# A change to a kernel

A Trainium2 kernel in Tile for eight cores. Each change is traced through the code before it is run; then its result is given, and at the end why.

## The inputs

From the reference program:

~~~python
D_MODEL = 1024
BATCH = 1
SEQ = 512
DEPTH = 1
PLE_DIM = 256
D_CONV = 512
CONV_A_WIDTH = 3
N_HEADS = 4
HEAD_K = 128
HEAD_V = 128
D_DN_K = N_HEADS * HEAD_K
D_DN_V = N_HEADS * HEAD_V
CONV_DN_WIDTH = 3
CHUNK = 64
D_FF = 4 * D_MODEL
EPS = 1e-6
SPLITS = (D_CONV, D_CONV, D_CONV, 2 * D_DN_K + D_DN_V, D_DN_V,
          N_HEADS, N_HEADS, N_HEADS, N_HEADS, D_MODEL, D_MODEL)
D_IN_PROJ = sum(SPLITS)
kernel_name = "hybrid_gated_conv_deltanet_encoder_block"
_drawn_inputs = setup_float32
def setup_float32(seed: int = 0) -> dict:
    key = jax.random.key(0)
    ks = jax.random.split(key, 24)
    L = DEPTH
    f32 = jnp.float32
    def dense(k, fan_in, fan_out):
        return jax.random.normal(k, (L, fan_in, fan_out), f32) * fan_in ** -0.5
    def gain(k, n):
        return 1.0 + 0.02 * jax.random.normal(k, (L, n), f32)
    a_log_f = jnp.log(jax.random.uniform(ks[5], (L, N_HEADS), f32, 1.0, 16.0))
    a_log_b = jnp.log(jax.random.uniform(ks[6], (L, N_HEADS), f32, 1.0, 16.0))
    def dt_bias(k):
        u = jax.random.uniform(k, (L, N_HEADS), f32)
        dt = jnp.exp(u * (jnp.log(0.1) - jnp.log(0.001)) + jnp.log(0.001))
        return dt + jnp.log(-jnp.expm1(-dt))
    return {
        "x": jax.random.normal(ks[0], (BATCH, SEQ, D_MODEL), f32),
        "p": jax.random.normal(ks[1], (DEPTH, BATCH, SEQ, PLE_DIM), f32),
        "g_mix": gain(ks[2], D_MODEL),
        "w_in": dense(ks[3], D_MODEL, D_IN_PROJ),
        "conv_a": jax.random.normal(ks[4], (L, CONV_A_WIDTH, D_CONV), f32) * CONV_A_WIDTH ** -0.5,
        "conv_qkv": jax.random.normal(ks[7], (L, CONV_DN_WIDTH, 2 * D_DN_K + D_DN_V), f32) * CONV_DN_WIDTH ** -0.5,
        "a_log_f": a_log_f,
        "a_log_b": a_log_b,
        "dt_bias_f": dt_bias(ks[8]),
        "dt_bias_b": dt_bias(ks[9]),
        "g_dn_norm": gain(ks[10], HEAD_V),
        "w_a_out": dense(ks[11], D_CONV, D_MODEL),
        "w_dn_out": dense(ks[12], D_DN_V, D_MODEL),
        "w_o": dense(ks[13], D_MODEL, D_MODEL),
        "g_ffn": gain(ks[14], D_MODEL),
        "w_ff1": dense(ks[15], D_MODEL, D_FF),
        "w_ff2": dense(ks[16], D_FF, D_MODEL),
        "g_ple": gain(ks[17], D_MODEL),
        "w_ple_gate": dense(ks[18], D_MODEL, D_MODEL),
        "w_ple_proj": dense(ks[19], PLE_DIM, D_MODEL),
        "g_final": 1.0 + 0.02 * jax.random.normal(ks[20], (D_MODEL,), f32),
    }
def setup_float32(seed=0):
    import zlib
    import numpy as np
    out = dict(_drawn_inputs(seed))
    spreads = {}
    factors = {'g_mix': 2.929,
     'a_log_f': 24.317,
     'g_dn_norm': 35.199,
     'g_ffn': 13.674,
     'g_ple': 200.0,
     'g_final': 25.949,
     'dt_bias_f': 51.32,
     'w_ple_gate': 24.48,
     'p': 8.0,
     'w_ple_proj': 8.0}
    for name, (base, spread) in spreads.items():
        noise = np.random.default_rng([zlib.crc32(name.encode()), seed]).standard_normal(out[name].shape)
        drawn = base * np.exp(spread * noise) if base else spread * noise
        out[name] = __import__('jax').numpy.asarray(drawn.astype(out[name].dtype))
    for name, factor in factors.items():
        out[name] = (out[name] * factor).astype(out[name].dtype)
    return out
def setup_inputs():
    return {k: jnp.asarray(v).astype(jnp.bfloat16) for k, v in setup_float32(0).items()}
~~~

## The kernel

This version passes the check below. Parts that the changes do not touch are left out, as marked.

~~~python
import numpy as np
import ml_dtypes
import concourse.bass as bass
import concourse.tile as tile
from concourse import mybir
BF = mybir.dt.bfloat16
F32 = mybir.dt.float32
F16 = mybir.dt.float16
SYNC = mybir.DependencyInfo(mybir.DependencyClass.Sync, mybir.DependencyReason.DATA)
NOSYNC = mybir.DependencyInfo(mybir.DependencyClass.NoSync, mybir.DependencyReason.DATA)
ACT = mybir.ActivationFunctionType
ALU = mybir.AluOpType
GROUPS = [list(range(8))]
EPS = 1e-6
def input_shard_spec():
    eight = ("core_a", "core_b", "hbm")
    return {
        "w_ff1": (None, None, eight),
        "w_ff2": (None, eight, None),
    }
def _tables():
    i = np.arange(128)
    j_, i_ = np.meshgrid(i, i, indexing="ij")
    ident = (j_ == i_).astype(np.float32)
# ... lines 25 to 28 left out
        same = (j_ // (2 * b)) == (i_ // (2 * b))
        masks.append((same & ((j_ // b) % 2 == 0) & ((i_ // b) % 2 == 1)).astype(np.float32))
    fold = ((j_ % 64) == (i_ % 64)).astype(np.float32)
    low = (j_ > i_).astype(np.float32)
# ... lines 33 to 35 left out
def kernel(tc, ins, outs):
# ... lines 37 to 40 left out
    t_bf = nc.inline_tensor(tab_bf, name="tab_bf")
    w_in = ins["w_in"][0].rearrange("(k p) c -> p k c", p=128)
    from contextlib import ExitStack
    with ExitStack() as es:
        sb = es.enter_context(tc.sbuf_pool(name="sb", bufs=1))
        pp = es.enter_context(tc.psum_pool(name="pp", bufs=1))
        def T(name, shape, dt=BF):
            return sb.tile(shape, dt, name=name)
        def TT(name, shape, dt, tag, bufs):
            return sb.tile(shape, dt, name=name, tag=tag, bufs=bufs)
        def PS(shape, dt=F32, tag="ps"):
            return pp.tile(shape, dt, name=tag, tag=tag, bufs={"ps": 3, "pq": 3, "pf": 2}[tag])
        H_PIECES = 4
        F_PIECES = ((0, 1), (2, 3), (4, 5), (6,), (7,))
        rec_e = T("rec_e", [128, 8, 6, 32])
# ... lines 56 to 60 left out
        cc = es.enter_context(tc.collective(replica_groups=GROUPS, shared_outs=shared, sems=len(shared)))
# ... lines 62 to 64 left out
        def table(name, after=()):
            p = nc.scalar.preload_act_table_set(name)
            for a in after:
                tc.add_manual_dep(p.ins, a.ins.name, NOSYNC, reason="table order")
            def use(a):
                tc.add_manual_dep(a.ins, p.ins.name, NOSYNC, reason="table order")
                return a
            return use
        with tc.manual_schedule(engines={mybir.EngineType.SP}):
# ... lines 74 to 84 left out
            ps_w = PS([128, 512], tag="pq")
            def keep_warm(n, width):
                for _ in range(n):
                    nc.tensor.matmul(ps_w[:, 0:width], lhsT=warm[:, 0:128], rhs=warm[:, 0:width], start=True, stop=True)
            keep_warm(10, 512)
            tab_ln = table("natural_log_exp_and_others")
            x_all = TT("x_all", [128, 4, 1024], BF, "s_x", 1)
            x_sb = [x_all[:, n, :] for n in range(4)]
            for n in range(4):
# ... lines 94 to 109 left out
            for i, (nm, off) in enumerate((("k", 2048), ("q", 1536), ("v", 2560))):
                wq[nm] = w_qkv[:, i]
                nc.sync.dma_start(out=wq[nm], in_=w_in[:, :, bass.ds(off + hd * 128, 128)])
                if i == 0:
                    nc.scalar.dma_start(out=w_ab[:], in_=w_in[:, :, 3584:3600])
                    nc.scalar.dma_start(out=cb[:], in_=t_bf[:])
            for i, (nm, off) in enumerate((("b", 0), ("x", 1024), ("c", 512), ("z", 3072))):
                wq[nm] = w_bxcz[:, i]
                nc.sync.dma_start(out=wq[nm], in_=w_in[:, :, bass.ds(off + hd * 128, 128)])
# ... lines 119 to 123 left out
            w_a = T("w_a", [128, 4, 1024])
            nc.sync.dma_start(out=w_a[:], in_=ins["w_a_out"][0].rearrange("(k p) c -> p k c", p=128))
            w_d = T("w_d", [128, 4, 1024])
            nc.sync.dma_start(out=w_d[:], in_=ins["w_dn_out"][0].rearrange("(k p) c -> p k c", p=128))
            x_own = T("x_own", [64, 1024])
            p_own = T("p_own", [64, 256])
# ... lines 130 to 139 left out
        ident = cp[:, 0, :]
        perm = T("perm", [128, 128])
        nc.vector.tensor_copy(perm[:], cp[:, bass.ds(dr, 1), :].rearrange("p o c -> p (o c)"))
        incl, low = cb[:, 0, :], cb[:, 1, :]
# ... lines 144 to 152 left out
        xT = TT("xT", [128, 8, 512], BF, "s_xT", 1)
        ssq = T("ssq", [128, 4], F32)
        lnx = T("lnx", [128, 4], F32)
        rx = T("rx", [128, 4], F32)
        rx_row = T("rx_row", [128, 512], F32)
        rx_loc = T("rx_loc", [128, 4], F32)
        gm = T("gm", [128, 8], F32)
        ps = PS([128, 8], BF)
        nc.tensor.transpose(ps[:], rows0[:], ident[0:8, 0:8])
        nc.vector.tensor_copy(gm[:], ps[:])
        ps = PS([128, 36], BF)
# ... lines 164 to 171 left out
        diag = T("diag", [128, 4, 3, 128], F16)
        for j in range(3):
            nc.vector.tensor_scalar(out=diag[:, 1, j, :], in0=ident, scalar1=taps[:, j, 1:2], scalar2=None, op0=ALU.mult)
        def stat(n):
            junk = TT(f"junk{n}", [128, 1024], BF, "f2k", 6)
            if n % 2 == 0:
                nc.scalar.activation(junk[:], x_sb[n], ACT.Square, accum_out=ssq[:, n:n + 1])
            else:
                nc.vector.scalar_tensor_tensor(out=junk[:], in0=x_sb[n], scalar=1.0, in1=x_sb[n],
                                               op0=ALU.mult, op1=ALU.mult, accum_out=ssq[:, n:n + 1])
        def transposes(hf):
            for k in range(8):
                ps = PS([128, 256], BF, tag=("ps", "pf")[k % 2])
                for n in range(2):
                    nc.tensor.transpose(ps[:, 128 * n:128 * n + 128], x_sb[2 * hf + n][:, 128 * k:128 * k + 128], perm[:])
                keep_warm(1, 256)
                dst = xT[:, k, 256 * hf:256 * hf + 256]
                if k % 2 == 0:
                    nc.scalar.activation(dst, ps[:], ACT.Copy, scale=gm[:, k:k + 1])
                else:
                    nc.vector.tensor_scalar(out=dst, in0=ps[:], scalar1=gm[:, k:k + 1], scalar2=None, op0=ALU.mult)
        def split(name, src, n):
            hi = T(name + "_hi", [128, n])
            nc.vector.tensor_copy(hi[:], src)
            lo = T(name + "_lo", [128, n])
            nc.vector.tensor_tensor(lo[:], src, hi[:], ALU.subtract)
            return hi, lo
        def rows_of(ps, parts, n0, n1, rhs):
            for n in range(n0, n1):
                for i, p in enumerate(parts):
                    nc.tensor.matmul(ps[:, 128 * (n - n0):128 * (n - n0) + 128], lhsT=p[:, n - n0:n - n0 + 1].to_broadcast([128, 128]),
                                     rhs=rhs, start=(i == 0), stop=(i == 1))
        ln_exp = []
        ps_l = PS([128, 4], tag="pq")
        def rstd(hf):
            hs = slice(2 * hf, 2 * hf + 2)
            tab_ln(nc.scalar.activation(lnx[:, hs], ssq[:, hs], ACT.Ln, scale=1.0 / 1024, bias=eps_t[:]))
            ln_exp.append(tab_ln(nc.scalar.activation(rx[:, hs], lnx[:, hs], ACT.Exp, scale=-0.5)))
            parts = split(f"rx{hf}", rx[:, hs], 2)
            ps = PS([128, 256], tag="pq")
            rows_of(ps, parts, 2 * hf, 2 * hf + 2, perm[:])
            nc.scalar.activation(rx_row[:, 256 * hf:256 * hf + 256], ps[:], ACT.Copy)
            for i, p in enumerate(parts):
                nc.tensor.matmul(ps_l[:, hs], lhsT=perm[:], rhs=p[:], start=(i == 0), stop=(i == 1))
        stat(0)
        transposes(0)
        stat(1)
        rstd(0)
        transposes(1)
        stat(2)
        stat(3)
        rstd(1)
        nc.vector.tensor_copy(rx_loc[:], ps_l[:])
        ps = PS([128, 16], tag="pq")
# ... lines 226 to 232 left out
        dtb = sc2[:, 1:2]
        tab_sp = table("softplus", ln_exp)
        def proj(w, lo, hi, tag):
            ps = PS([128, hi - lo], tag=tag)
            for k in range(8):
                nc.tensor.matmul(ps[:], lhsT=w[:, k, :], rhs=xT[:, k, lo:hi], start=(k == 0), stop=(k == 7))
            return ps
        act = {}
        exp_tanh = []
        def qkv(nm, t, tag, halves):
            ps = proj(wq[nm], 0, 512, tag)
            pre = T(f"pre_{nm}", [128, 514], F16)
            nc.gpsimd.memset(pre[:, 0:1], 0.0)
            nc.gpsimd.memset(pre[:, 513:514], 0.0)
            o = T(f"act_{nm}", [128, 512], F16)
            act[nm] = o
            cuts = ((0, 257), (257, 512)) if halves else ((0, 512),)
            for lo, hi in cuts:
                nc.vector.tensor_tensor(pre[:, 1 + lo:1 + hi], ps[:, lo:hi], rx_row[:, lo:hi], ALU.mult)
            cuts = ((0, 256), (256, 512)) if halves else ((0, 512),)
            for lo, hi in cuts:
                pc2 = PS([128, hi - lo], tag=tag)
                for j in range(3):
                    nc.tensor.matmul(pc2[:], lhsT=diag[:, t, j, :], rhs=pre[:, lo + j:hi + j], start=(j == 0), stop=(j == 2))
                th = TT(f"th_{nm}", [128, hi - lo], F32, "th_k" if halves else "f2k", 2 if halves else 6)
                exp_tanh.append(tab_exp(nc.scalar.activation(th[:], pc2[:], ACT.Tanh)))
                nc.vector.scalar_tensor_tensor(out=o[:, lo:hi], in0=th[:], scalar=1.0, in1=pc2[:], op0=ALU.add, op1=ALU.mult)
        ps_ab = PS([128, 4, 16], tag="pq")
# ... lines 261 to 264 left out
        ab = T("ab", [128, 4, 2], F32)
        nc.vector.tensor_tensor(ab[:], ps_ab[:, :, bass.ds(4 * dr + hd, 2, 8)],
                                rx_loc[:].unsqueeze(2).to_broadcast([128, 4, 2]), ALU.mult)
        sp_in = T("sp_in", [128, 8], F32)
        nc.vector.tensor_scalar(out=sp_in[:, 0:4], in0=ab[:, :, 1], scalar1=dtb, scalar2=None, op0=ALU.add)
        nc.vector.tensor_scalar(out=sp_in[:, 4:8], in0=ab[:, :, 0], scalar1=-1.0, scalar2=None, op0=ALU.mult)
        sp = T("sp", [128, 8], F32)
        tab_exp = table("exp_and_others", [tab_sp(nc.scalar.activation(sp[:], sp_in[:], ACT.Softplus))])
        gneg = T("gneg", [128, 4], F32)
# ... lines 274 to 278 left out
        g_parts = split("gneg", gneg[:], 4)
        gneg_f = (T("gneg_hf", [128, 4], F32), T("gneg_lf", [128, 4], F32))
        nc.vector.tensor_copy(gneg_f[0][:], g_parts[0][:])
        nc.vector.tensor_tensor(gneg_f[1][:], gneg[:], gneg_f[0][:], ALU.subtract)
        g_low = [TT(f"g_low{i}", [128, 4, 128], BF, "g_low", 2) for i in range(2)]
        ps_s = PS([128, 4, 128], tag="pq")
        for n in range(4):
            for i in range(2):
                nc.vector.tensor_scalar(out=g_low[i][:, n, :], in0=low, scalar1=gneg_f[i][:, n:n + 1], scalar2=None, op0=ALU.mult)
# ... lines 288 to 296 left out
        NT = T("NT", [128, 4, 128], F16)
        nm_all = TT("nm_all", [128, 7, 4, 128], F16, "big", 1)
        nm = [nm_all[:, l] for l in range(7)]
        P, X = [None, None], [None, None]
# ... lines 301 to 331 left out
        def lower(l):
            for g in range(2):
                ps = PS([128, 2, 128])
                for n in range(2):
                    nc.tensor.matmul(ps[:, n, :], lhsT=nm[l][:, 2 * g + n, :], rhs=X[g][:, n, :], start=True, stop=True)
                Y[g] = TT(f"Y{l}{g}", [128, 2, 128], F16, f"Y{g}", 2)
                nc.scalar.activation(Y[g][:], ps[:], ACT.Copy)
        Y = [None, None]
        lower(1)
        for l in range(1, 7):
            Yl = list(Y)
            if l < 6:
                for g in range(2):
                    ps = PS([128, 2, 128])
                    for n in range(2):
                        if g == 0:
                            nc.tensor.matmul(ps[:, n, :], lhsT=ident, rhs=X[g][:, n, :], start=True, stop=False)
                        nc.tensor.matmul(ps[:, n, :], lhsT=P[g][:, n, :], rhs=Yl[g][:, n, :], start=(g == 1), stop=True)
# ... lines 350 to 355 left out
                lower(l + 1)
            for g in range(2):
                ps = PS([128, 2, 128])
                for n in range(2):
                    nc.tensor.matmul(ps[:, n, :], lhsT=Yl[g][:, n, :], rhs=P[g][:, n, :], start=True, stop=True)
# ... lines 361 to 366 left out
        ps = PS([128, 12], tag="pq")
# ... lines 368 to 381 left out
        ps = PS([128, 4, 128], tag="pq")
# ... lines 383 to 385 left out
        ps = PS([128, 4, 128], tag="pq")
# ... lines 387 to 390 left out
        qkv("q", 0, "pq", False)
# ... lines 392 to 394 left out
        ps = PS([128, 512], tag="pq")
# ... lines 396 to 402 left out
        ps = PS([128, 512], tag="pq")
# ... lines 404 to 410 left out
        ps = PS([128, 4], tag="pq")
# ... lines 412 to 417 left out
        ps = PS([128, 512], tag="pq")
# ... lines 419 to 421 left out
        UW = T("UW", [128, 4, 256])
# ... lines 423 to 429 left out
        MT = T("MT", [128, 2, 128])
# ... lines 431 to 435 left out
        S = []
        for n in range(3):
# ... lines 438 to 442 left out
            nc.scalar.activation(s_[:], ps[:], ACT.Copy)
            S.append(s_)
        ps = PS([128, 3, 128], tag="pq")
# ... lines 446 to 460 left out
        inc = cc.remote_dma_broadcast_einops(rec_o[:], snd_o[:], remote_sem=cc.sems[1], rearrange="R p S c -> S p R c")
        cc.wait_inc(cc.sems[1], inc, acquire=[rec_o[:]])
        snd_e = T("snd_e", [128, 8, 6, 32])
        def slot(m):
            return snd_e[:, :, m, :]
        def v32(ap):
            return ap.rearrange("p (j c) -> p j c", c=32)
        def TE(name, n, dt=F32):
            return TT(name, [128, n], dt, "te", 6)
        ps = PS([128, 64], BF, tag="pf")
        nc.tensor.transpose(ps[:], rows[:], ident[0:64, 0:64])
        pc = T("pc", [128, 64], F32)
        nc.vector.tensor_copy(pc[:], ps[:])
        g_ffn, g_ple, g_dn = pc[:, 32:40], pc[:, 40:48], pc[:, 48:49]
        tapa = T("tapa", [128, 24], F32)
        nc.vector.tensor_copy(tapa[:, 0:12], pc[:, 0:12])
        nc.vector.tensor_copy(tapa[:, 12:24].rearrange("p (j h) -> p j h", h=4), pc[:, 0:12].rearrange("p (j h) -> p j h", h=4)[:, ::-1, :])
        taps_a = T("taps_a", [128, 3], F32)
        nc.vector.tensor_copy(taps_a[:], tapa[:, bass.ds(dr * 12 + hd, 3, 4)])
        for j in range(3):
            nc.gpsimd.tensor_scalar(diag[:, 3, j, :], ident, taps_a[:, j:j + 1], None, op0=ALU.mult)
        ps_b = proj(wq["b"], 0, 257, "pf")
        bsb = TE("bsb", 257)
        nc.vector.tensor_tensor(bsb[:], ps_b[:], rx_row[:, 0:257], ALU.mult)
        ps_x = proj(wq["x"], 0, 257, "pf")
        xsb = TE("xsb", 257)
        nc.vector.tensor_tensor(xsb[:], ps_x[:], rx_row[:, 0:257], ALU.mult)
        bx = T("bx", [128, 258])
        nc.gpsimd.memset(bx[:, 0:1], 0.0)
        nc.gpsimd.tensor_tensor(bx[:, 1:258], bsb[:], xsb[:], ALU.mult)
        ps_c = proj(wq["c"], 0, 256, "pf")
        csb = TE("csb", 256)
        nc.vector.tensor_tensor(csb[:], ps_c[:], rx_row[:, 0:256], ALU.mult)
        ps = PS([128, 256], tag="pf")
        for j in range(3):
            nc.tensor.matmul(ps[:], lhsT=diag[:, 3, j, :], rhs=bx[:, j:j + 256], start=(j == 0), stop=(j == 2))
        nc.vector.tensor_tensor(slot(0), v32(ps[:]), v32(csb[:]), ALU.mult)
        ps_z = proj(wq["z"], 0, 256, "pf")
        zh = TE("zh", 256)
        nc.vector.scalar_tensor_tensor(out=zh[:], in0=ps_z[:], scalar=0.5, in1=rx_row[:, 0:256], op0=ALU.mult, op1=ALU.mult)
        zt = TE("zt", 256)
        exp_tanh.append(tab_exp(nc.scalar.activation(zt[:], zh[:], ACT.Tanh)))
        nc.vector.scalar_tensor_tensor(out=slot(1), in0=v32(zt[:]), scalar=1.0, in1=v32(zh[:]), op0=ALU.add, op1=ALU.mult)
        for i, (nm_, c) in enumerate((("ga", 0), ("ga", 1), ("gd", 0), ("gd", 1))):
            ps = proj(wg[nm_][:, :, 128 * c:128 * c + 128], 0, 256, "pf")
            gh = TE(f"gh{i}", 256)
            nc.vector.tensor_tensor(gh[:], ps[:], rx_row[:, 0:256], ALU.mult)
            gt = TE(f"gt{i}", 256)
            exp_tanh.append(tab_exp(nc.scalar.activation(gt[:], gh[:], ACT.Tanh, scale=0.5)))
            nc.gpsimd.tensor_scalar(slot(2 + i), v32(gt[:]), 0.5, 0.5, op0=ALU.mult, op1=ALU.add)
        inc = cc.remote_dma_broadcast_einops(rec_e[:], snd_e[:], remote_sem=cc.sems[0], rearrange="R p S m c -> S p R m c")
        cc.wait_inc(cc.sems[0], inc, acquire=[rec_e[:]])
        def unpack(name, m, eng):
            t = T(name, [128, 4, 64])
            eng(t[:, :, 0:32], rec_e[:, 0:8:2, m, :])
            eng(t[:, :, 32:64], rec_e[:, 1:8:2, m, ::-1])
            return t
        def act_copy(o, i):
            nc.scalar.activation(o, i, ACT.Copy)
        zg = T("zg", [128, 4, 64])
        nc.vector.tensor_scalar(out=zg[:, :, 0:32], in0=rec_e[:, 0:8:2, 1, :], scalar1=g_dn, scalar2=None, op0=ALU.mult)
        got_e = nc.vector.tensor_scalar(out=zg[:, :, 32:64], in0=rec_e[:, 1:8:2, 1, ::-1], scalar1=g_dn, scalar2=None, op0=ALU.mult)
# ... lines 523 to 525 left out
        def load_after(tile_, src, dep):
            d = nc.sync.dma_start(out=tile_[:], in_=src.rearrange("(k p) c -> p k c", p=128))
            tc.add_manual_dep(d.ins, dep.ins.name, SYNC, reason="keep the queues free for the exchange")
# ... lines 529 to 534 left out
        ps = PS([128, 256])
        nc.tensor.matmul(ps[:], lhsT=ones_b[:], rhs=osq[:], start=True, stop=True)
        lno = TT("lno", [128, 256], F32, "te", 6)
        tab_ln2(nc.scalar.activation(lno[:], ps[:], ACT.Ln, scale=1.0 / 128, bias=eps_t[:]))
        ro = TT("ro", [128, 256], F32, "te", 6)
        tab_th = table("exp_and_others", [tab_ln2(nc.scalar.activation(ro[:], lno[:], ACT.Exp, scale=-0.5))])
        oz = TT("oz", [128, 4, 64], F32, "te", 6)
# ... lines 542 to 569 left out
        h1 = T("h1", [128, 8, 64], F32)
        hsq = T("hsq", [128, 8, 2, 64])
        for g in range(H_PIECES):
# ... lines 573 to 583 left out
            inc = cc.remote_dma_broadcast_einops(rec_h[g][:], s[:], remote_sem=sem_h[g], repeat="R p k c -> S p R k c")
            cc.wait_inc(sem_h[g], inc, acquire=[rec_h[g][:]])
        ps_f = [PS([128, 512], tag=("ps", "ps", "ps", "pq")[m]) for m in range(4)]
        for g in range(H_PIECES):
# ... lines 588 to 592 left out
        w_2 = TT("w_2", [128, 4, 1024], BF, "s_x", 1)
        load_after(w_2, ins["w_ff2"][0], last_h)
        w_gt = []
        for i, tag in enumerate(("s_xT", "s_g")):
            t = TT(f"w_g{i}", [128, 4, 1024], BF, tag, 1)
            load_after(t, ins["w_ple_gate"][0, 512 * i:512 * i + 512], last_h)
            w_gt.append(t)
        fa = TT("fa", [128, 4, 512], BF, "big", 1)
        for m in range(4):
            for c in range(2):
                cs = slice(256 * c, 256 * c + 256)
                r = TT(f"fr{m}", [128, 256], F32, "te", 6)
                nc.scalar.activation(r[:], ps_f[m][:, cs], ACT.Relu)
                nc.vector.tensor_tensor(fa[:, m, cs], r[:], r[:], ALU.mult)
        ps = PS([128, 65], tag="pf")
# ... lines 608 to 620 left out
        ps = PS([128, 2, 64], BF, tag="pf")
# ... lines 622 to 624 left out
        ps = PS([128, 512], tag="pf")
# ... lines 626 to 630 left out
        tail = es.enter_context(tc.manual_schedule(engines={mybir.EngineType.PE}))
# ... lines 632 to 637 left out
        for d, m in order:
# ... lines 639 to 641 left out
            if m == 3:
# ... lines 643 to 648 left out
                if j == len(F_PIECES[i]) - 1:
                    inc = cc.remote_dma_broadcast_einops(rec_f[i][:], snd_f[i][:], remote_sem=sem_f[i], rearrange="R p S k c -> S p R k c")
                    cc.wait_inc(sem_f[i], inc, acquire=[rec_f[i][:]])
        h2f = T("h2f", [128, 8, 64], F32)
        h2g = T("h2g", [128, 8, 64])
# ... lines 654 to 657 left out
        ps_m = PS([128, 1], tag="pf")
        def reduce(i):
            pcs = F_PIECES[i]
            n = len(pcs)
            ks = slice(pcs[0], pcs[-1] + 1)
            ps = PS([128, n, 64])
            nc.tensor.matmul(ps[:], lhsT=ident, rhs=h1r[:, ks], start=True, stop=False)
            for r in range(8):
                nc.tensor.matmul(ps[:], lhsT=ident, rhs=rec_f[i][:, r], start=False, stop=(r == 7))
            nc.scalar.activation(h2f[:, ks], ps[:], ACT.Copy)
            nc.vector.tensor_tensor(h2g[:, ks], h2f[:, ks], g_ple[:, ks].unsqueeze(2).to_broadcast([128, n, 64]), ALU.mult)
            nc.scalar.activation(h2s2[:, ks], h2f[:, ks].unsqueeze(2).to_broadcast([128, n, 2, 64]), ACT.Square)
            nc.vector.tensor_copy(h2b[:, ks], h2f[:, ks])
        def gate(i):
            for k in F_PIECES[i]:
                for c in range(2):
                    nc.tensor.matmul(ps_g[64 * c:64 * c + 64, :], lhsT=h2g[:, k, :], rhs=w_gt[k // 4][:, k % 4, 512 * c:512 * c + 512],
                                     start=(k == 0), stop=(k == 7))
        def square_sum(i):
            for k in F_PIECES[i]:
                nc.tensor.matmul(ps_m[:], lhsT=h2s2[:, k].rearrange("p a c -> p (a c)"), rhs=ones_b[:, 0:1], start=(k == 0), stop=(k == 7))
        def residual(i):
            for k in F_PIECES[i]:
                c = k // 4
                nc.tensor.matmul(ps_h[64 * c:64 * c + 64, 128 * (k % 4):128 * (k % 4) + 128], lhsT=h2b[:, k, :], rhs=ident, start=True, stop=True)
# ... lines 683 to 698 left out
        gate(4)
        square_sum(4)
# ... lines 701 to 717 left out
        ps = PS([128, 2])
# ... lines 719 to 726 left out
        for c in range(2):
            cs = slice(256 * c, 256 * c + 256)
            nc.vector.scalar_tensor_tensor(out=yo[:, c, :], in0=h3[:, cs], scalar=rs3[:], in1=gf[:, cs], op0=ALU.mult, op1=ALU.mult)
            inc = cc.remote_dma_broadcast_einops(rec_y[c][:], yo[:, c, :], remote_sem=sem_y[c], repeat="R p c -> S p R c")
            cc.wait_inc(sem_y[c], inc, acquire=[rec_y[c][:]])
        for c in range(2):
            for h in range(2):
# ... lines 734 to 743 left out
~~~

## The check

Each version is built for the chip and then run in the instruction-level simulator with its race detector on. The run must end, and the outputs must be finite and agree with the reference within bounds. A version can fail by a data race, a semaphore race, a deadlock, NaN or inf, wrong values, a read of memory that it has not written, or a refusal by the build. The simulator fills memory that was never written with NaN and refuses most reads of bytes that still belong to an earlier tile. Tile gives a tile its slot at its first write; tiles of one tag take their slots in the order in which the code first writes them, while other ready work may be reordered; a deadlock over slots is found when the kernel is built. The race detector takes semaphore waits and drains, with what follows from them, as order. Queue order serves between TensorE's matmuls and transposes, except in the row-tile case below; on another engine it does not order a compute instruction's write after an earlier compute instruction's read, whatever the distance. It also counts as data races, when nothing orders them, two engines on one PSUM bank and 32-partition quadrant, reads included; two matmuls from different row tiles of one tiling mode into one bank and quadrant; and two Pool instructions in which different Q7 cores both read or both write the same 16 partitions, the cores being counted from each operand's start partition. A wait on an engine's compute instruction covers its earlier compute instructions. Most reads of SBUF or PSUM bytes last written under another tensor's name are refused, padding included.

## Change 1, to the kernel above

~~~diff
--- before.py
+++ after.py
@@ -49,7 +49,7 @@
         def TT(name, shape, dt, tag, bufs):
             return sb.tile(shape, dt, name=name, tag=tag, bufs=bufs)
         def PS(shape, dt=F32, tag="ps"):
-            return pp.tile(shape, dt, name=tag, tag=tag, bufs={"ps": 3, "pq": 3, "pf": 2}[tag])
+            return pp.tile(shape, dt, name=tag, tag=tag, bufs={"ps": 4, "pq": 2, "pf": 2}[tag])
         H_PIECES = 4
         F_PIECES = ((0, 1), (2, 3), (4, 5), (6,), (7,))
         rec_e = T("rec_e", [128, 8, 6, 32])
@@ -89,6 +89,7 @@
             keep_warm(10, 512)
             tab_ln = table("natural_log_exp_and_others")
             x_all = TT("x_all", [128, 4, 1024], BF, "s_x", 1)
+            xn = TT("xn", [128, 4, 1024], F16, "s_xn", 1)
             x_sb = [x_all[:, n, :] for n in range(4)]
             for n in range(4):
                 blk = n + dr * (3 - 2 * n)
@@ -111,8 +112,8 @@
                 wq[nm] = w_qkv[:, i]
                 nc.sync.dma_start(out=wq[nm], in_=w_in[:, :, bass.ds(off + hd * 128, 128)])
                 if i == 0:
-                    nc.scalar.dma_start(out=w_ab[:], in_=w_in[:, :, 3584:3600])
-                    nc.scalar.dma_start(out=cb[:], in_=t_bf[:])
+                    nc.sync.dma_start(out=w_ab[:], in_=w_in[:, :, 3584:3600])
+                    nc.sync.dma_start(out=cb[:], in_=t_bf[:])
             for i, (nm, off) in enumerate((("b", 0), ("x", 1024), ("c", 512), ("z", 3072))):
                 wq[nm] = w_bxcz[:, i]
                 nc.sync.dma_start(out=wq[nm], in_=w_in[:, :, bass.ds(off + hd * 128, 128)])
@@ -138,7 +139,7 @@
             w_o = T("w_o", [128, 8, 1024])
             nc.sync.dma_start(out=w_o[:], in_=ins["w_o"][0].rearrange("(k p) c -> p k c", p=128))
         ident = cp[:, 0, :]
-        perm = T("perm", [128, 128])
+        perm = T("perm", [128, 128], F16)
         nc.vector.tensor_copy(perm[:], cp[:, bass.ds(dr, 1), :].rearrange("p o c -> p (o c)"))
         incl, low = cb[:, 0, :], cb[:, 1, :]
         fold_f = T("fold_f", [128, 128], F32)
@@ -150,12 +151,10 @@
         nc.vector.memset(half[:, 4:8], -0.5)
         eps_t = T("eps_t", [128, 1], F32)
         nc.vector.memset(eps_t[:], EPS)
-        xT = TT("xT", [128, 8, 512], BF, "s_xT", 1)
+        xT = TT("xT", [128, 8, 512], F16, "s_xT", 1)
         ssq = T("ssq", [128, 4], F32)
         lnx = T("lnx", [128, 4], F32)
         rx = T("rx", [128, 4], F32)
-        rx_row = T("rx_row", [128, 512], F32)
-        rx_loc = T("rx_loc", [128, 4], F32)
         gm = T("gm", [128, 8], F32)
         ps = PS([128, 8], BF)
         nc.tensor.transpose(ps[:], rows0[:], ident[0:8, 0:8])
@@ -181,9 +180,9 @@
                                                op0=ALU.mult, op1=ALU.mult, accum_out=ssq[:, n:n + 1])
         def transposes(hf):
             for k in range(8):
-                ps = PS([128, 256], BF, tag=("ps", "pf")[k % 2])
+                ps = PS([128, 256], F16, tag=("ps", "pf")[k % 2])
                 for n in range(2):
-                    nc.tensor.transpose(ps[:, 128 * n:128 * n + 128], x_sb[2 * hf + n][:, 128 * k:128 * k + 128], perm[:])
+                    nc.tensor.transpose(ps[:, 128 * n:128 * n + 128], xn[:, 2 * hf + n, 128 * k:128 * k + 128], perm[:])
                 keep_warm(1, 256)
                 dst = xT[:, k, 256 * hf:256 * hf + 256]
                 if k % 2 == 0:
@@ -202,26 +201,20 @@
                     nc.tensor.matmul(ps[:, 128 * (n - n0):128 * (n - n0) + 128], lhsT=p[:, n - n0:n - n0 + 1].to_broadcast([128, 128]),
                                      rhs=rhs, start=(i == 0), stop=(i == 1))
         ln_exp = []
-        ps_l = PS([128, 4], tag="pq")
-        def rstd(hf):
+        def normalize(hf):
             hs = slice(2 * hf, 2 * hf + 2)
             tab_ln(nc.scalar.activation(lnx[:, hs], ssq[:, hs], ACT.Ln, scale=1.0 / 1024, bias=eps_t[:]))
             ln_exp.append(tab_ln(nc.scalar.activation(rx[:, hs], lnx[:, hs], ACT.Exp, scale=-0.5)))
-            parts = split(f"rx{hf}", rx[:, hs], 2)
-            ps = PS([128, 256], tag="pq")
-            rows_of(ps, parts, 2 * hf, 2 * hf + 2, perm[:])
-            nc.scalar.activation(rx_row[:, 256 * hf:256 * hf + 256], ps[:], ACT.Copy)
-            for i, p in enumerate(parts):
-                nc.tensor.matmul(ps_l[:, hs], lhsT=perm[:], rhs=p[:], start=(i == 0), stop=(i == 1))
+            for n in (2 * hf, 2 * hf + 1):
+                nc.vector.tensor_scalar(out=xn[:, n, :], in0=x_sb[n], scalar1=rx[:, n:n + 1], scalar2=None, op0=ALU.mult)
         stat(0)
-        transposes(0)
         stat(1)
-        rstd(0)
-        transposes(1)
+        normalize(0)
         stat(2)
         stat(3)
-        rstd(1)
-        nc.vector.tensor_copy(rx_loc[:], ps_l[:])
+        normalize(1)
+        transposes(0)
+        transposes(1)
         ps = PS([128, 16], tag="pq")
         nc.tensor.matmul(ps[:], lhsT=ones_b[0:1, :], rhs=sc_row[:], start=True, stop=True)
         sc_all = T("sc_all", [128, 16], F32)
@@ -240,16 +233,18 @@
         act = {}
         exp_tanh = []
         def qkv(nm, t, tag, halves):
-            ps = proj(wq[nm], 0, 512, tag)
             pre = T(f"pre_{nm}", [128, 514], F16)
             nc.gpsimd.memset(pre[:, 0:1], 0.0)
             nc.gpsimd.memset(pre[:, 513:514], 0.0)
             o = T(f"act_{nm}", [128, 512], F16)
             act[nm] = o
-            cuts = ((0, 257), (257, 512)) if halves else ((0, 512),)
+            cuts = ((0, 256), (256, 512)) if halves else ((0, 512),)
             for lo, hi in cuts:
-                nc.vector.tensor_tensor(pre[:, 1 + lo:1 + hi], ps[:, lo:hi], rx_row[:, lo:hi], ALU.mult)
-            cuts = ((0, 256), (256, 512)) if halves else ((0, 512),)
+                ps = proj(wq[nm], lo, hi, tag)
+                if lo == 0:
+                    nc.scalar.activation(pre[:, 1 + lo:1 + hi], ps[:], ACT.Copy)
+                else:
+                    nc.vector.tensor_copy(pre[:, 1 + lo:1 + hi], ps[:])
             for lo, hi in cuts:
                 pc2 = PS([128, hi - lo], tag=tag)
                 for j in range(3):
@@ -262,14 +257,13 @@
             for k in range(8):
                 nc.tensor.matmul(ps_ab[:, n, :], lhsT=xT[:, k, 128 * n:128 * n + 128], rhs=w_ab[:, k, :],
                                  start=(k == 0), stop=(k == 7))
-        ab = T("ab", [128, 4, 2], F32)
-        nc.vector.tensor_tensor(ab[:], ps_ab[:, :, bass.ds(4 * dr + hd, 2, 8)],
-                                rx_loc[:].unsqueeze(2).to_broadcast([128, 4, 2]), ALU.mult)
-        sp_in = T("sp_in", [128, 8], F32)
-        nc.vector.tensor_scalar(out=sp_in[:, 0:4], in0=ab[:, :, 1], scalar1=dtb, scalar2=None, op0=ALU.add)
-        nc.vector.tensor_scalar(out=sp_in[:, 4:8], in0=ab[:, :, 0], scalar1=-1.0, scalar2=None, op0=ALU.mult)
+        sp_in = T("sp_in", [128, 2, 4], F32)
+        nc.vector.tensor_scalar(out=sp_in[:, 0], in0=ps_ab[:, :, bass.ds(4 * dr + hd + 8, 1)].rearrange("p n o -> p (n o)"),
+                                scalar1=dtb, scalar2=None, op0=ALU.add)
+        nc.vector.tensor_scalar(out=sp_in[:, 1], in0=ps_ab[:, :, bass.ds(4 * dr + hd, 1)].rearrange("p n o -> p (n o)"),
+                                scalar1=-1.0, scalar2=None, op0=ALU.mult)
         sp = T("sp", [128, 8], F32)
-        tab_exp = table("exp_and_others", [tab_sp(nc.scalar.activation(sp[:], sp_in[:], ACT.Softplus))])
+        tab_exp = table("exp_and_others", [tab_sp(nc.scalar.activation(sp[:], sp_in[:].rearrange("p a n -> p (a n)"), ACT.Softplus))])
         gneg = T("gneg", [128, 4], F32)
         nc.vector.tensor_scalar(out=gneg[:], in0=sp[:, 0:4], scalar1=nega[:], scalar2=-1.0, op0=ALU.mult, op1=ALU.mult)
         beta = T("beta", [128, 4], F32)
@@ -277,14 +271,13 @@
         nbeta = T("nbeta", [128, 4], F32)
         nc.vector.tensor_scalar(out=nbeta[:], in0=beta[:], scalar1=-1.0, scalar2=None, op0=ALU.mult)
         g_parts = split("gneg", gneg[:], 4)
-        gneg_f = (T("gneg_hf", [128, 4], F32), T("gneg_lf", [128, 4], F32))
-        nc.vector.tensor_copy(gneg_f[0][:], g_parts[0][:])
-        nc.vector.tensor_tensor(gneg_f[1][:], gneg[:], gneg_f[0][:], ALU.subtract)
         g_low = [TT(f"g_low{i}", [128, 4, 128], BF, "g_low", 2) for i in range(2)]
         ps_s = PS([128, 4, 128], tag="pq")
+        for i in range(2):
+            nc.vector.tensor_tensor(g_low[i][:], low.unsqueeze(1).to_broadcast([128, 4, 128]),
+                                    g_parts[i][:].unsqueeze(2).to_broadcast([128, 4, 128]), ALU.mult)
         for n in range(4):
             for i in range(2):
-                nc.vector.tensor_scalar(out=g_low[i][:, n, :], in0=low, scalar1=gneg_f[i][:, n:n + 1], scalar2=None, op0=ALU.mult)
                 nc.tensor.matmul(ps_s[:, n, :], lhsT=g_low[i][:, n, :], rhs=incl, start=(i == 0), stop=(i == 1))
         e_all = T("e_all", [128, 4, 128], BF)
         exp_tanh.append(tab_exp(nc.scalar.activation(e_all[:], ps_s[:], ACT.Exp)))
@@ -329,35 +322,31 @@
                 nc.tensor.matmul(ps[:, n, :], lhsT=P[g][:, n, :], rhs=ident, start=True, stop=True)
             X[g] = TT(f"X0{g}", [128, 2, 128], F16, f"X{g}", 2)
             nc.scalar.activation(X[g][:], ps[:], ACT.Copy)
-        def lower(l):
+        for l in range(1, 7):
+            Y = [None, None]
             for g in range(2):
                 ps = PS([128, 2, 128])
                 for n in range(2):
                     nc.tensor.matmul(ps[:, n, :], lhsT=nm[l][:, 2 * g + n, :], rhs=X[g][:, n, :], start=True, stop=True)
                 Y[g] = TT(f"Y{l}{g}", [128, 2, 128], F16, f"Y{g}", 2)
                 nc.scalar.activation(Y[g][:], ps[:], ACT.Copy)
-        Y = [None, None]
-        lower(1)
-        for l in range(1, 7):
-            Yl = list(Y)
             if l < 6:
                 for g in range(2):
                     ps = PS([128, 2, 128])
                     for n in range(2):
                         if g == 0:
                             nc.tensor.matmul(ps[:, n, :], lhsT=ident, rhs=X[g][:, n, :], start=True, stop=False)
-                        nc.tensor.matmul(ps[:, n, :], lhsT=P[g][:, n, :], rhs=Yl[g][:, n, :], start=(g == 1), stop=True)
+                        nc.tensor.matmul(ps[:, n, :], lhsT=P[g][:, n, :], rhs=Y[g][:, n, :], start=(g == 1), stop=True)
                     Xn = TT(f"X{l}{g}", [128, 2, 128], F16, f"X{g}", 2)
                     if g == 0:
                         nc.scalar.activation(Xn[:], ps[:], ACT.Copy)
                     else:
                         nc.vector.tensor_tensor(Xn[:], ps[:], X[g][:], ALU.add)
                     X[g] = Xn
-                lower(l + 1)
             for g in range(2):
                 ps = PS([128, 2, 128])
                 for n in range(2):
-                    nc.tensor.matmul(ps[:, n, :], lhsT=Yl[g][:, n, :], rhs=P[g][:, n, :], start=True, stop=True)
+                    nc.tensor.matmul(ps[:, n, :], lhsT=Y[g][:, n, :], rhs=P[g][:, n, :], start=True, stop=True)
                 Pn = TT(f"P{l}{g}", [128, 2, 128], F16, f"P{g}", 2)
                 nc.vector.tensor_tensor(Pn[:], ps[:], P[g][:], ALU.add)
                 P[g] = Pn
@@ -388,7 +377,7 @@
             nc.tensor.matmul(ps[:, n, :], lhsT=kT[:, 128 * n:128 * n + 128], rhs=ident, start=True, stop=True)
         nc.vector.tensor_tensor(vk[:, :, 128:256], ps[:], egc[:, 0:4].unsqueeze(2).to_broadcast([128, 4, 128]), ALU.mult)
         nc.vector.tensor_tensor(kd[:], ps[:], r2d[:].unsqueeze(2).to_broadcast([128, 4, 128]), ALU.mult)
-        qkv("q", 0, "pq", False)
+        qkv("q", 0, "pf", False)
         qT = act["q"]
         e_in = T("e_in", [128, 4, 128])
         nc.gpsimd.tensor_tensor(e_in[:], e_all[:], incl.unsqueeze(1).to_broadcast([128, 4, 128]), ALU.mult)
@@ -419,6 +408,50 @@
         rows_of(ps, split("rq", rq[:], 4), 0, 4, ident)
         rq_row = TT("rq_row", [128, 512], F32, "f2k", 6)
         nc.scalar.activation(rq_row[:], ps[:], ACT.Copy)
+        snd_e = T("snd_e", [128, 8, 6, 32])
+        def slot(m):
+            return snd_e[:, :, m, :]
+        def v32(ap):
+            return ap.rearrange("p (j c) -> p j c", c=32)
+        def TE(name, n, dt=F32):
+            return TT(name, [128, n], dt, "te", 5)
+        ps = PS([128, 64], BF, tag="pf")
+        nc.tensor.transpose(ps[:], rows[:], ident[0:64, 0:64])
+        pc = T("pc", [128, 64], F32)
+        nc.vector.tensor_copy(pc[:], ps[:])
+        g_ffn, g_ple, g_dn = pc[:, 32:40], pc[:, 40:48], pc[:, 48:49]
+        tapa = T("tapa", [128, 24], F32)
+        nc.vector.tensor_copy(tapa[:, 0:12], pc[:, 0:12])
+        nc.vector.tensor_copy(tapa[:, 12:24].rearrange("p (j h) -> p j h", h=4), pc[:, 0:12].rearrange("p (j h) -> p j h", h=4)[:, ::-1, :])
+        taps_a = T("taps_a", [128, 3], F32)
+        nc.vector.tensor_copy(taps_a[:], tapa[:, bass.ds(dr * 12 + hd, 3, 4)])
+        for j in range(3):
+            nc.gpsimd.tensor_scalar(diag[:, 3, j, :], ident, taps_a[:, j:j + 1], None, op0=ALU.mult)
+        ps_b = proj(wq["b"], 0, 257, "pf")
+        bsb = TE("bsb", 257)
+        nc.scalar.activation(bsb[:], ps_b[:], ACT.Copy)
+        ps_x = proj(wq["x"], 0, 257, "pf")
+        bx = T("bx", [128, 258])
+        nc.gpsimd.memset(bx[:, 0:1], 0.0)
+        nc.vector.tensor_tensor(bx[:, 1:258], ps_x[:], bsb[:], ALU.mult)
+        ps_c = proj(wq["c"], 0, 256, "pf")
+        csb = TE("csb", 256)
+        nc.scalar.activation(csb[:], ps_c[:], ACT.Copy)
+        ps = PS([128, 256], tag="pf")
+        for j in range(3):
+            nc.tensor.matmul(ps[:], lhsT=diag[:, 3, j, :], rhs=bx[:, j:j + 256], start=(j == 0), stop=(j == 2))
+        nc.vector.tensor_tensor(slot(0), v32(ps[:]), v32(csb[:]), ALU.mult)
+        ps_z = proj(wq["z"], 0, 256, "pf")
+        zt = TE("zt", 256)
+        exp_tanh.append(tab_exp(nc.scalar.activation(zt[:], ps_z[:], ACT.Tanh, scale=0.5)))
+        nc.vector.scalar_tensor_tensor(out=slot(1), in0=v32(zt[:]), scalar=1.0, in1=v32(ps_z[:]), op0=ALU.add, op1=ALU.mult)
+        for i, (nm_, c) in enumerate((("ga", 0), ("ga", 1), ("gd", 0), ("gd", 1))):
+            ps = proj(wg[nm_][:, :, 128 * c:128 * c + 128], 0, 256, "pf")
+            gt = TE(f"gt{i}", 256)
+            exp_tanh.append(tab_exp(nc.scalar.activation(gt[:], ps[:], ACT.Tanh, scale=0.5)))
+            nc.gpsimd.tensor_scalar(slot(2 + i), v32(gt[:]), 0.5, 0.5, op0=ALU.mult, op1=ALU.add)
+        inc = cc.remote_dma_broadcast_einops(rec_e[:], snd_e[:], remote_sem=cc.sems[0], rearrange="R p S m c -> S p R m c")
+        cc.wait_inc(cc.sems[0], inc, acquire=[rec_e[:]])
         UW = T("UW", [128, 4, 256])
         for n in range(4):
             ps = PS([128, 256])
@@ -440,7 +473,7 @@
             if n:
                 nc.tensor.matmul(ps[:], lhsT=MT[:, n - 1, :], rhs=S[-1][:], start=False, stop=True)
             s_ = T(f"S{n}", [128, 128])
-            nc.scalar.activation(s_[:], ps[:], ACT.Copy)
+            exp_tanh.append(nc.scalar.activation(s_[:], ps[:], ACT.Copy))
             S.append(s_)
         ps = PS([128, 3, 128], tag="pq")
         for n in (1, 2, 3):
@@ -460,56 +493,6 @@
                                     rq_row[:, 256 * g:256 * g + 256].rearrange("p (j c) -> p j c", c=32), ALU.mult)
         inc = cc.remote_dma_broadcast_einops(rec_o[:], snd_o[:], remote_sem=cc.sems[1], rearrange="R p S c -> S p R c")
         cc.wait_inc(cc.sems[1], inc, acquire=[rec_o[:]])
-        snd_e = T("snd_e", [128, 8, 6, 32])
-        def slot(m):
-            return snd_e[:, :, m, :]
-        def v32(ap):
-            return ap.rearrange("p (j c) -> p j c", c=32)
-        def TE(name, n, dt=F32):
-            return TT(name, [128, n], dt, "te", 6)
-        ps = PS([128, 64], BF, tag="pf")
-        nc.tensor.transpose(ps[:], rows[:], ident[0:64, 0:64])
-        pc = T("pc", [128, 64], F32)
-        nc.vector.tensor_copy(pc[:], ps[:])
-        g_ffn, g_ple, g_dn = pc[:, 32:40], pc[:, 40:48], pc[:, 48:49]
-        tapa = T("tapa", [128, 24], F32)
-        nc.vector.tensor_copy(tapa[:, 0:12], pc[:, 0:12])
-        nc.vector.tensor_copy(tapa[:, 12:24].rearrange("p (j h) -> p j h", h=4), pc[:, 0:12].rearrange("p (j h) -> p j h", h=4)[:, ::-1, :])
-        taps_a = T("taps_a", [128, 3], F32)
-        nc.vector.tensor_copy(taps_a[:], tapa[:, bass.ds(dr * 12 + hd, 3, 4)])
-        for j in range(3):
-            nc.gpsimd.tensor_scalar(diag[:, 3, j, :], ident, taps_a[:, j:j + 1], None, op0=ALU.mult)
-        ps_b = proj(wq["b"], 0, 257, "pf")
-        bsb = TE("bsb", 257)
-        nc.vector.tensor_tensor(bsb[:], ps_b[:], rx_row[:, 0:257], ALU.mult)
-        ps_x = proj(wq["x"], 0, 257, "pf")
-        xsb = TE("xsb", 257)
-        nc.vector.tensor_tensor(xsb[:], ps_x[:], rx_row[:, 0:257], ALU.mult)
-        bx = T("bx", [128, 258])
-        nc.gpsimd.memset(bx[:, 0:1], 0.0)
-        nc.gpsimd.tensor_tensor(bx[:, 1:258], bsb[:], xsb[:], ALU.mult)
-        ps_c = proj(wq["c"], 0, 256, "pf")
-        csb = TE("csb", 256)
-        nc.vector.tensor_tensor(csb[:], ps_c[:], rx_row[:, 0:256], ALU.mult)
-        ps = PS([128, 256], tag="pf")
-        for j in range(3):
-            nc.tensor.matmul(ps[:], lhsT=diag[:, 3, j, :], rhs=bx[:, j:j + 256], start=(j == 0), stop=(j == 2))
-        nc.vector.tensor_tensor(slot(0), v32(ps[:]), v32(csb[:]), ALU.mult)
-        ps_z = proj(wq["z"], 0, 256, "pf")
-        zh = TE("zh", 256)
-        nc.vector.scalar_tensor_tensor(out=zh[:], in0=ps_z[:], scalar=0.5, in1=rx_row[:, 0:256], op0=ALU.mult, op1=ALU.mult)
-        zt = TE("zt", 256)
-        exp_tanh.append(tab_exp(nc.scalar.activation(zt[:], zh[:], ACT.Tanh)))
-        nc.vector.scalar_tensor_tensor(out=slot(1), in0=v32(zt[:]), scalar=1.0, in1=v32(zh[:]), op0=ALU.add, op1=ALU.mult)
-        for i, (nm_, c) in enumerate((("ga", 0), ("ga", 1), ("gd", 0), ("gd", 1))):
-            ps = proj(wg[nm_][:, :, 128 * c:128 * c + 128], 0, 256, "pf")
-            gh = TE(f"gh{i}", 256)
-            nc.vector.tensor_tensor(gh[:], ps[:], rx_row[:, 0:256], ALU.mult)
-            gt = TE(f"gt{i}", 256)
-            exp_tanh.append(tab_exp(nc.scalar.activation(gt[:], gh[:], ACT.Tanh, scale=0.5)))
-            nc.gpsimd.tensor_scalar(slot(2 + i), v32(gt[:]), 0.5, 0.5, op0=ALU.mult, op1=ALU.add)
-        inc = cc.remote_dma_broadcast_einops(rec_e[:], snd_e[:], remote_sem=cc.sems[0], rearrange="R p S m c -> S p R m c")
-        cc.wait_inc(cc.sems[0], inc, acquire=[rec_e[:]])
         def unpack(name, m, eng):
             t = T(name, [128, 4, 64])
             eng(t[:, :, 0:32], rec_e[:, 0:8:2, m, :])
@@ -518,8 +501,8 @@
         def act_copy(o, i):
             nc.scalar.activation(o, i, ACT.Copy)
         zg = T("zg", [128, 4, 64])
-        nc.vector.tensor_scalar(out=zg[:, :, 0:32], in0=rec_e[:, 0:8:2, 1, :], scalar1=g_dn, scalar2=None, op0=ALU.mult)
-        got_e = nc.vector.tensor_scalar(out=zg[:, :, 32:64], in0=rec_e[:, 1:8:2, 1, ::-1], scalar1=g_dn, scalar2=None, op0=ALU.mult)
+        nc.vector.tensor_scalar(out=zg[:, :, 0:32], in0=rec_e[:, 0:8:2, 1, :], scalar1=g_dn, scalar2=0.5, op0=ALU.mult, op1=ALU.mult)
+        got_e = nc.vector.tensor_scalar(out=zg[:, :, 32:64], in0=rec_e[:, 1:8:2, 1, ::-1], scalar1=g_dn, scalar2=0.5, op0=ALU.mult, op1=ALU.mult)
         tab_ln2 = table("natural_log_exp_and_others", exp_tanh)
         os_ = T("os_", [128, 4, 64], F32)
         nc.vector.tensor_tensor(os_[:], rec_o[:, 0:8:2, :], rec_o[:, 1:8:2, ::-1], ALU.add)
@@ -534,11 +517,11 @@
         nc.scalar.activation(osq[:], os_[:].rearrange("p h c -> p (h c)"), ACT.Square)
         ps = PS([128, 256])
         nc.tensor.matmul(ps[:], lhsT=ones_b[:], rhs=osq[:], start=True, stop=True)
-        lno = TT("lno", [128, 256], F32, "te", 6)
+        lno = TT("lno", [128, 256], F32, "te", 5)
         tab_ln2(nc.scalar.activation(lno[:], ps[:], ACT.Ln, scale=1.0 / 128, bias=eps_t[:]))
-        ro = TT("ro", [128, 256], F32, "te", 6)
+        ro = TT("ro", [128, 256], F32, "te", 5)
         tab_th = table("exp_and_others", [tab_ln2(nc.scalar.activation(ro[:], lno[:], ACT.Exp, scale=-0.5))])
-        oz = TT("oz", [128, 4, 64], F32, "te", 6)
+        oz = TT("oz", [128, 4, 64], F32, "te", 5)
         nc.vector.tensor_tensor(oz[:], os_[:], zg[:], ALU.mult)
         yd = T("yd", [128, 4, 64])
         nc.vector.tensor_tensor(yd[:], oz[:], ro[:].rearrange("p (h c) -> p h c", h=4), ALU.mult)
@@ -567,6 +550,7 @@
                     nc.tensor.matmul(ps[:, mm, :], lhsT=w_d[:, k, 128 * m:128 * m + 128], rhs=yd[:, k, :], start=(k == 0), stop=(k == 3))
             nc.vector.tensor_tensor(md[:, gs], ps[:], sg[:, 1, gs], ALU.mult)
             nc.vector.tensor_tensor(mg[:, gs], md[:, gs], ma[:, gs], ALU.add)
+        es.enter_context(tc.manual_schedule(engines={mybir.EngineType.PE}))
         h1 = T("h1", [128, 8, 64], F32)
         hsq = T("hsq", [128, 8, 2, 64])
         for g in range(H_PIECES):
@@ -583,27 +567,15 @@
             nc.scalar.activation(hsq[:, gs], ps[:].unsqueeze(2).to_broadcast([128, 2, 2, 64]), ACT.Square)
             inc = cc.remote_dma_broadcast_einops(rec_h[g][:], s[:], remote_sem=sem_h[g], repeat="R p k c -> S p R k c")
             cc.wait_inc(sem_h[g], inc, acquire=[rec_h[g][:]])
-        ps_f = [PS([128, 512], tag=("ps", "ps", "ps", "pq")[m]) for m in range(4)]
-        for g in range(H_PIECES):
+        ps_f = [PS([128, 512], tag="ps") for m in range(4)]
+        def ffn1(g):
             for m in range(4):
                 for kk in range(2):
                     k = 2 * g + kk
                     nc.tensor.matmul(ps_f[m][:], lhsT=w_1[:, k, 128 * m:128 * m + 128], rhs=rec_h[g][:, :, kk, :],
                                      start=(k == 0), stop=(k == 7))
-        w_2 = TT("w_2", [128, 4, 1024], BF, "s_x", 1)
-        load_after(w_2, ins["w_ff2"][0], last_h)
-        w_gt = []
-        for i, tag in enumerate(("s_xT", "s_g")):
-            t = TT(f"w_g{i}", [128, 4, 1024], BF, tag, 1)
-            load_after(t, ins["w_ple_gate"][0, 512 * i:512 * i + 512], last_h)
-            w_gt.append(t)
-        fa = TT("fa", [128, 4, 512], BF, "big", 1)
-        for m in range(4):
-            for c in range(2):
-                cs = slice(256 * c, 256 * c + 256)
-                r = TT(f"fr{m}", [128, 256], F32, "te", 6)
-                nc.scalar.activation(r[:], ps_f[m][:, cs], ACT.Relu)
-                nc.vector.tensor_tensor(fa[:, m, cs], r[:], r[:], ALU.mult)
+        ffn1(0)
+        ffn1(1)
         ps = PS([128, 65], tag="pf")
         for k in range(8):
             nc.tensor.matmul(ps[:, 0:64], lhsT=ones_b[:], rhs=hsq[:, k, 0, :], start=(k == 0), stop=(k == 7))
@@ -628,7 +600,22 @@
                 nc.tensor.matmul(ps[64 * c:64 * c + 64, :], lhsT=pT[:, k, :], rhs=w_p[:, k, 512 * c:512 * c + 512], start=(k == 0), stop=(k == 1))
         pj = TT("pj", [128, 512], F32, "f2k", 6)
         nc.scalar.activation(pj[:], ps[:], ACT.Copy, scale=0.5)
-        tail = es.enter_context(tc.manual_schedule(engines={mybir.EngineType.PE}))
+        ffn1(2)
+        ffn1(3)
+        w_2 = TT("w_2", [128, 4, 1024], BF, "s_x", 1)
+        load_after(w_2, ins["w_ff2"][0], last_h)
+        w_gt = []
+        for i, tag in enumerate(("s_xT", "s_g")):
+            t = TT(f"w_g{i}", [128, 4, 1024], BF, tag, 1)
+            load_after(t, ins["w_ple_gate"][0, 512 * i:512 * i + 512], last_h)
+            w_gt.append(t)
+        fa = TT("fa", [128, 4, 512], BF, "big", 1)
+        for m in range(4):
+            for c in range(2):
+                cs = slice(256 * c, 256 * c + 256)
+                r = TT(f"fr{m}", [128, 256], F32, "te", 5)
+                nc.scalar.activation(r[:], ps_f[m][:, cs], ACT.Relu)
+                nc.vector.tensor_tensor(fa[:, m, cs], r[:], r[:], ALU.mult)
         order = []
         order += [(d, m) for m in range(3) for d in range(4)] + [(d, 3) for d in range(4)]
         order += [(d, m) for d in range(4, 8) for m in range(4)]
@@ -696,8 +683,8 @@
         for i in (2, 3):
             square_sum(i)
             residual(i)
+        square_sum(4)
         gate(4)
-        square_sum(4)
         residual(4)
         ms2 = T("ms2", [128, 1], F32)
         nc.vector.tensor_scalar(out=ms2[:], in0=ps_m[:], scalar1=4.0 / 1024, scalar2=rh4[:], op0=ALU.mult, op1=ALU.add)
~~~

### Trace

1. Hunks in order.
 - `PS`: tag bufs go from 3/3/2 to 4/2/2 for ps/pq/pf.
 - New `xn` F16, tag `s_xn`; the `w_ab` and `cb` loads move to `nc.sync`; `perm` and `xT` become F16; `rx_row`, `rx_loc` and `ps_l` go.
 - `transposes` reads `xn`; `rstd` becomes `normalize`; the prologue order changes.
 - `qkv` projects in two halves; `sp_in` is read from `ps_ab`; `g_low` is built by two broadcast multiplies.
 - `lower` is inlined; q moves to tag pf; the `snd_e` block and its exchange move ahead of `UW`; te goes from 6 to 5 bufs.
 - `S` copies join `exp_tanh`; `zg` gains 0.5; manual PE order starts before `h1`; `ffn1` is split around the pf work; `square_sum(4)` and `gate(4)` swap.

2. PSUM total. 4+2+2 = 8 banks, and each tile fits one 2 KiB bank. The Trainium skill's PSUM page gives 8 banks per partition, so capacity is met exactly. What matters is simultaneous lifetimes.

3. pq with two slots, early part. `ps_w` takes one slot until its last printed `keep_warm`, in `transposes(1)`. Before, `ps_l` and the `ps` of `rstd` filled the other two; both are gone. The [128,16] tile, `ps_ab`, `ps_s`, [128,12] and the later pq tiles are each evacuated into SBUF. Even if an unseen `keep_warm` kept `ps_w` alive, one slot would serve a sequential chain, and no printed stretch holds two of those chain tiles across each other.

4. `normalize`. `xn[:, n, :]` is written for n = 0,1 and then n = 2,3, from `x_sb[n]` and `rx[:, n:n+1]`. `rx` comes from `ssq[:, hs]`, filled by `stat(0)`, `stat(1)` before `normalize(0)` and by `stat(2)`, `stat(3)` before `normalize(1)`. `transposes(0)` reads n = 0,1 and `transposes(1)` reads 2,3, all written first. No read of NaN fill arises.

5. Transpose types. Input `xn` F16, identity `perm` F16, output `PS([128, 256], F16...)`. The PSUM page says transposes write the input dtype uncast, with 2-byte elements paired into words; runs of 128 start at byte 0 and byte 256, even in length, so every pair is aligned. The second transpose clears the bank's bits but not its data. `keep_warm` between writes `ps_w`, another bank. The types agree.

6. Is a bf16 weight against an F16 `xT` legal? `proj` has `lhsT=w[:, k, :]` BF and `rhs=xT` F16. The printed passing line `lhsT=ident, rhs=X[g]` is likewise BF against F16, so the build accepts the mix. Range: normalised x times a gain near 2.9 stays far below fp16 limits.

7. Scaling. x is scaled per token before the permutation, so xT columns carry the permuted tokens already scaled; `rx_row` and `rx_loc` multiplied the same factor after projection. Dropping all their uses is consistent: qkv, `ab`, b, x, c, z and the gates each lost their multiply.

8. `qkv` cuts. lo=0 writes pre columns 1..256 from `ps[:]` of width 256; lo=256 writes 257..512; memsets fill 0 and 513. The convolution loop starts after both: its first half reads columns 0..257, its second 256..513. All are written. Each projection tile is freed by its copy, and `pc2` by the DVE line after the tanh, so two pf slots rotate without a cycle.

9. `sp_in`. Old `ds(4*dr+hd, 2, 8)`: index 1 is offset +8, used with `dtb`; index 0 was negated. New: `sp_in[:, 0]` from +8 with `dtb`, `sp_in[:, 1]` from +0 times -1. Flattened a-major gives 0:4 and 4:8 as before. Maximum offset is 4+3+8 = 15, inside 16. Does `"p n o -> p (n o)"` fold when n steps 16? o has size 1, so the folded pattern is step 16, count 4, which one dimension can express. The single PSUM input per DVE instruction is legal.

10. `g_low`. The multiply of `low` by the bf16 hi or lo part gives the same product that the fp32 copies gave; both inputs start at partition 0. Both tiles are written whole before `g_low[i][:, n, :]` is read for n = 0..3.

11. Levels. At l=1, Y comes from X0 with `nm[1]`; X is then updated from P and Y; P is updated from Y and the old P. At l=3 likewise; at l=6 only P changes. The old code computed `lower(l + 1)` from the new X, which the new next trip does. The arithmetic is identical, and X, Y and P keep two slots each.

12. Moved block. `rows`, `wg`, `xT`, `diag` and `tab_exp` are in use before this point. `bx`: column 0 memset, 1..257 from `ps_x` times `bsb`; the matmul reads up to j+256 = 258 columns. `ps_b` is freed by its ACT copy, which feeds `bsb`; `ps_x` by the DVE multiply; `ps_c` and the convolution tile follow. With `ps_z`, ACT reads it for `zt` and the DVE reads it next; the DVE also reads `zt`, which orders the two readers of that bank.

13. Factor. Old slot 1 was (tanh+1)·z/2; the new one is (tanh+1)·z, and `zg` multiplies by 0.5 on both halves. These cancel. Each core sends `snd_e` before waiting on `sems[0]`, and `rec_o` keeps `sems[1]`; no wait gains a second source.

14. Tables. `tab_ln2` now also follows the `S` copies. Those need only earlier PE work, never an Ln result, so no cycle forms.

15. te with five slots. Before the exchange the tiles are `bsb`, `csb`, `zt`, `gt0..3`; each dies at its DVE or Pool reader. `lno`, `ro` and `oz` need three. `fr` tiles die after each square. Five suffice.

16. Manual PE order. All four `h1` pieces precede `ffn1(0)`, so every core sends before its PE needs `rec_h`. `ps_f` takes four ps slots and holds them to the Relu. Between `ffn1(1)` and `ffn1(2)` the printed tiles are [128,65], [128,2,64] and [128,512], all `tag="pf"`; none asks for ps.

17. Four FFN2 accumulators are open together (d = 0..3 for m = 0..2). Their tags lie in left-out lines. At that point ps has four slots held until the Relus, with two pq and two pf free; formerly two pq and two pf were free as well, plus what the Relus release. The name `tail` is dropped; no printed line uses it.

18. End. `square_sum(4)` writes `ps_m` and `gate(4)` writes `ps_g`, separate tiles with independent groups; each still gets k=7 last. The swap alters no value.

19. Space. `xn` adds 8 KiB; `rx_row` (2 KiB), one te slot (about 1 KiB) and small tiles go. The total cannot be formed because many tiles are left out.

20. Weighing. No printed line yields a race, stale read or wrong factor. The residual risks are the unseen tags in FFN2 and the SBUF total. The riskiest new arrangement is `ps_f` holding every ps slot under fixed PE order, and the three `tag="pf"` lines between the halves close it. The forecast is that the version passes.

Verdict before the run: it passes the check (chance of passing: 75 in 100).

### Result

The version passed the check.

## Why change 1 passed

A near version deadlocked:

~~~text
concourse.bass_interp.DeadlockException: Deadlock detected!
Tile xn_146 (needed by I-230, InstTensorScalarPtr from kernel.py::209) is waiting for a slot of tag 's_xn' of pool 'sb' (bufs=1); all of that tag's slots are held by w_d_180.
If the tiles on a line above must be live at the same time, raise bufs= for their tag or give some of them another tag.
Core 0, ins I-241, InstMatmult from kernel.py::185 deadlocked waiting for instruction I-230, InstTensorScalarPtr from kernel.py::209 to complete in instruction I-241
Core 0, ins I-242, InstMatmult from kernel.py::185 deadlocked waiting for instruction I-231, InstTensorScalarPtr from kernel.py::209 to complete in instruction I-242
[cut]
~~~

From that version to this one:

~~~diff
--- before.py
+++ after.py
@@ -125,5 +125,5 @@
             w_a = T("w_a", [128, 4, 1024])
             nc.sync.dma_start(out=w_a[:], in_=ins["w_a_out"][0].rearrange("(k p) c -> p k c", p=128))
-            w_d = TT("w_d", [128, 4, 1024], BF, "s_xn", 1)
+            w_d = T("w_d", [128, 4, 1024])
             nc.sync.dma_start(out=w_d[:], in_=ins["w_dn_out"][0].rearrange("(k p) c -> p k c", p=128))
             x_own = T("x_own", [64, 1024])
@@ -415,5 +415,5 @@
             return ap.rearrange("p (j c) -> p j c", c=32)
         def TE(name, n, dt=F32):
-            return TT(name, [128, n], dt, "te", 6)
+            return TT(name, [128, n], dt, "te", 5)
         ps = PS([128, 64], BF, tag="pf")
         nc.tensor.transpose(ps[:], rows[:], ident[0:64, 0:64])
@@ -518,9 +518,9 @@
         ps = PS([128, 256])
         nc.tensor.matmul(ps[:], lhsT=ones_b[:], rhs=osq[:], start=True, stop=True)
-        lno = TT("lno", [128, 256], F32, "te", 6)
+        lno = TT("lno", [128, 256], F32, "te", 5)
         tab_ln2(nc.scalar.activation(lno[:], ps[:], ACT.Ln, scale=1.0 / 128, bias=eps_t[:]))
-        ro = TT("ro", [128, 256], F32, "te", 6)
+        ro = TT("ro", [128, 256], F32, "te", 5)
         tab_th = table("exp_and_others", [tab_ln2(nc.scalar.activation(ro[:], lno[:], ACT.Exp, scale=-0.5))])
-        oz = TT("oz", [128, 4, 64], F32, "te", 6)
+        oz = TT("oz", [128, 4, 64], F32, "te", 5)
         nc.vector.tensor_tensor(oz[:], os_[:], zg[:], ALU.mult)
         yd = T("yd", [128, 4, 64])
@@ -614,5 +614,5 @@
             for c in range(2):
                 cs = slice(256 * c, 256 * c + 256)
-                r = TT(f"fr{m}", [128, 256], F32, "te", 6)
+                r = TT(f"fr{m}", [128, 256], F32, "te", 5)
                 nc.scalar.activation(r[:], ps_f[m][:, cs], ACT.Relu)
                 nc.vector.tensor_tensor(fa[:, m, cs], r[:], r[:], ALU.mult)
~~~

The riskiest new buffer is `xn`, 8 KiB per partition under tag `s_xn` with one slot. Its `TT(...)` call stands early, but a tile takes its slot at its first write. For `xn` that is the `tensor_scalar` in `normalize`, after the block of SP loads.

What keeps it right is `w_d = T("w_d", [128, 4, 1024])`, a slot of its own. In the near version the line was `TT("w_d", [128, 4, 1024], BF, "s_xn", 1)`. The load of `w_d` is written before `normalize`, so `w_d` took the only `s_xn` slot first. It is freed after its last reader, the matmul `lhsT=w_d[...], rhs=yd[...]`. `yd` depends on the exchanged attention results, hence on `xT`, hence on the transposes that read `xn`.

The cycle is therefore: `xn` waits for `w_d` to be released, and `w_d` waits for work that needs `xn`. The second half is read from the code; the message names the first directly: `xn_146`, needed by I-230, waits for `s_xn`, "held by w_d_180", and I-241 waits for I-230.

The deciding rule, that slots go in the order of first writes, is the build's and is confirmed by the message. The near version gave no program.

On a chip. No chip run of this version is shown, and a pass in the simulator leaves that open.

The trace in hindsight. The forecast was right. Three steps are worded too widely. Step 14 says that the `S` copies need "never an Ln result": they descend from `xn`, which `normalize` scales by a factor taken through `ACT.Ln` under `tab_ln`, and the later Ln under `tab_ln2` is not among their inputs. Steps 1 and 8 give two halves for `qkv`, but that holds only where `halves` is true: `qkv("q", 0, "pf", False)` makes one cut of 512 columns. Neither changes the outcome. The pass was reached through many closed checks, with steps 3, 15 and 16 on slots carrying the most. None asked who else could hold the single slot of `s_xn`: step 4 checked only that `xn` is written before it is read, and step 19 only its 8 KiB. That is where the near version broke.

Step 6 rested on the type of `ident`, a slice of `cp`, whose declaration is left out. Step 17 left the FFN2 tags open and step 19 the space total; the pass settles both for the build and the simulator.

To carry over. When a new tile and an early-loaded weight share a one-slot tag, order them by first write rather than by the `tile()` call, and check that the first holder's last reader does not depend on the second tile.
